# Reordered weight splitting around the norm transposes, and a regrouped token gather for the expert passes

A Trainium2 kernel in raw Bass, reviewed for correctness before it was run.

## The reference

~~~python
import math
import jax, jax.numpy as jnp
from jax import lax
import numpy as np
D_MODEL = 1024
BATCH = 1
SEQ = 256
DEPTH = 2
CHUNK = 64
HEAD_DIM = 64
ATT_HEADS = 8
ATT_KV_HEADS = 2
ATT_GROUP = ATT_HEADS // ATT_KV_HEADS
WINDOW = 128
WIN_CHUNKS = WINDOW // CHUNK
RET_HEADS = 4
RET_QK_DIM = 64
RET_V_DIM = 128
D_ATT = ATT_HEADS * HEAD_DIM
D_KV = ATT_KV_HEADS * HEAD_DIM
D_RQK = RET_HEADS * RET_QK_DIM
D_RET = RET_HEADS * RET_V_DIM
D_MIX = D_ATT + D_RET
D_IN = D_ATT + 2 * D_KV + 2 * D_RQK + 2 * D_RET
SPLIT_POINTS = [D_ATT, D_ATT + D_KV, D_ATT + 2 * D_KV, D_ATT + 2 * D_KV + D_RQK,
                D_ATT + 2 * D_KV + 2 * D_RQK, D_ATT + 2 * D_KV + 2 * D_RQK + D_RET]
N_BUCKETS = 32
MAX_DISTANCE = 128
D_FF = 2816
N_EXPERTS = 8
TOP_K = 2
N_DENSE = (DEPTH + 1) // 2
N_MOE = DEPTH // 2
EPS = 1e-6
NEG = -1e30
kernel_name = "hybrid_swa_sink_retention_moe_block"
f32 = jnp.float32
def rms_norm(x, g):
    xf = x.astype(f32)
    y = xf * lax.rsqrt(jnp.mean(xf * xf, axis=-1, keepdims=True) + EPS) * g.astype(f32)
    return y.astype(x.dtype)
def t5_bucket(rel):
    nb = N_BUCKETS // 2
    max_exact = nb // 2
    side = jnp.where(rel > 0, nb, 0)
    n = jnp.abs(rel)
    large = max_exact + (jnp.log(jnp.maximum(n, 1).astype(f32) / max_exact)
                         / math.log(MAX_DISTANCE / max_exact) * (nb - max_exact)).astype(jnp.int32)
    large = jnp.minimum(large, nb - 1)
    return side + jnp.where(n < max_exact, n, large)
def window_sink_attention(q, k, v, bias, sinks):
    B, S, _ = q.shape
    nc = S // CHUNK
    W = WIN_CHUNKS * CHUNK
    qc = q.reshape(B, nc, CHUNK, ATT_KV_HEADS, ATT_GROUP, HEAD_DIM)
    def window(t):
        tc = t.reshape(B, nc, CHUNK, ATT_KV_HEADS, HEAD_DIM)
        tp = jnp.pad(tc, ((0, 0), (WIN_CHUNKS - 1, 0), (0, 0), (0, 0), (0, 0)))
        return jnp.concatenate([tp[:, w:w + nc] for w in range(WIN_CHUNKS)], axis=2)
    kw, vw = window(k), window(v)
    s = jnp.einsum('bcqgrd,bckgd->bgrcqk', qc, kw).astype(f32) * (HEAD_DIM ** -0.5)
    s = s + bias.reshape(ATT_KV_HEADS, ATT_GROUP, 1, CHUNK, W).astype(f32)
    slot_chunk = (jnp.arange(nc)[:, None] - (WIN_CHUNKS - 1)
                  + jnp.arange(W)[None, :] // CHUNK)
    valid = slot_chunk >= 0
    s = jnp.where(valid[:, None, :], s, NEG)
    sink = sinks.reshape(ATT_KV_HEADS, ATT_GROUP, 1, 1, 1).astype(f32)
    m = jnp.maximum(jnp.max(s, axis=-1, keepdims=True), sink)
    p = jnp.exp(s - m)
    p = p / (jnp.sum(p, axis=-1, keepdims=True) + jnp.exp(sink - m))
    o = jnp.einsum('bgrcqk,bckgd->bcqgrd', p.astype(v.dtype), vw)
    return o.reshape(B, S, D_ATT)
def rotate_every_two(x):
    x1 = x[..., 0::2]
    x2 = x[..., 1::2]
    return jnp.stack([-x2, x1], axis=-1).reshape(x.shape)
def gated_retention(q, k, v, g):
    B, S, _ = q.shape
    nc = S // CHUNK
    dt = q.dtype
    q = q.reshape(B, S, RET_HEADS, RET_QK_DIM)
    k = k.reshape(B, S, RET_HEADS, RET_QK_DIM)
    v = v.reshape(B, S, RET_HEADS, RET_V_DIM)
    angle = 1.0 / (10000.0 ** jnp.linspace(0.0, 1.0, RET_QK_DIM // 2, dtype=f32))
    angle = jnp.repeat(angle, 2)
    theta = jnp.arange(S, dtype=f32)[:, None] * angle[None, :]
    sin = jnp.sin(theta)[:, None, :].astype(dt)
    cos = jnp.cos(theta)[:, None, :].astype(dt)
    q = q * cos + rotate_every_two(q) * sin
    k = (k * cos + rotate_every_two(k) * sin) * (RET_QK_DIM ** -0.5)
    log_gamma = jnp.log(1.0 - 2.0 ** (-5.0 - jnp.arange(RET_HEADS, dtype=f32)))
    n = jnp.arange(CHUNK, dtype=f32)
    diff = n[:, None] - n[None, :]
    inner_decay = jnp.where(diff >= 0, jnp.exp(log_gamma[:, None, None] * jnp.maximum(diff, 0.0)),
                            0.0).astype(dt)
    key_decay = jnp.exp(log_gamma[:, None] * (CHUNK - 1 - n)[None, :]).astype(dt)
    query_decay = jnp.exp(log_gamma[:, None] * (n + 1)[None, :]).astype(dt)
    chunk_decay = jnp.exp(log_gamma * CHUNK).astype(dt)
    qc = q.reshape(B, nc, CHUNK, RET_HEADS, RET_QK_DIM)
    kc = k.reshape(B, nc, CHUNK, RET_HEADS, RET_QK_DIM)
    vc = v.reshape(B, nc, CHUNK, RET_HEADS, RET_V_DIM)
    s = jnp.einsum('bcnhd,bcmhd->bchnm', qc, kc) * inner_decay
    inner = jnp.einsum('bchnm,bcmhe->bcnhe', s, vc)
    kv = jnp.einsum('bcmhd,hm,bcmhe->bchde', kc, key_decay, vc)
    def step(state, kv_c):
        return state * chunk_decay[None, :, None, None] + kv_c, state
    _, prev = lax.scan(step, jnp.zeros_like(kv[:, 0]), jnp.moveaxis(kv, 1, 0))
    cross = jnp.einsum('bcnhd,hn,cbhde->bcnhe', qc, query_decay, prev)
    o = (inner + cross).reshape(B, S, RET_HEADS, RET_V_DIM).astype(f32)
    o = o * lax.rsqrt(jnp.mean(o * o, axis=-1, keepdims=True) + EPS)
    o = o.reshape(B, S, D_RET) * jax.nn.silu(g.astype(f32))
    return o.astype(dt)
def swiglu(h, w_gate, w_up, w_down):
    return (jax.nn.silu(h @ w_gate) * (h @ w_up)) @ w_down
def moe_swiglu(h, router_w, w_gate, w_up, w_down):
    logits = (h @ router_w).astype(f32)
    top_val, top_idx = lax.top_k(logits, TOP_K)
    top_w = jax.nn.softmax(top_val, axis=-1)
    gates = jnp.sum(jax.nn.one_hot(top_idx, N_EXPERTS, dtype=f32) * top_w[..., None], axis=-2)
    y = jnp.zeros_like(h)
    for e in range(N_EXPERTS):
        y = y + gates[..., e:e + 1].astype(h.dtype) * swiglu(h, w_gate[e], w_up[e], w_down[e])
    return y
def setup_inputs(seed: int = 0) -> dict:
    key = jax.random.key(seed)
    ks = jax.random.split(key, 16)
    nrm = lambda k, shape, scale: jax.random.normal(k, shape, f32) * scale
    return {
        "x": nrm(ks[0], (BATCH, SEQ, D_MODEL), 1.0),
        "ln_mix": 1.0 + nrm(ks[1], (DEPTH, D_MODEL), 0.02),
        "w_in": nrm(ks[2], (DEPTH, D_MODEL, D_IN), D_MODEL ** -0.5),
        "w_out": nrm(ks[3], (DEPTH, D_MIX, D_MODEL), D_MIX ** -0.5),
        "rel_bias_table": nrm(ks[4], (N_BUCKETS, ATT_HEADS), 0.5),
        "sinks": nrm(ks[5], (DEPTH, ATT_HEADS), 1.0),
        "ln_ffn": 1.0 + nrm(ks[6], (DEPTH, D_MODEL), 0.02),
        "ffn_w_gate": nrm(ks[7], (N_DENSE, D_MODEL, D_FF), D_MODEL ** -0.5),
        "ffn_w_up": nrm(ks[8], (N_DENSE, D_MODEL, D_FF), D_MODEL ** -0.5),
        "ffn_w_down": nrm(ks[9], (N_DENSE, D_FF, D_MODEL), D_FF ** -0.5),
        "router_w": nrm(ks[10], (N_MOE, D_MODEL, N_EXPERTS), D_MODEL ** -0.5),
        "exp_w_gate": nrm(ks[11], (N_MOE, N_EXPERTS, D_MODEL, D_FF), D_MODEL ** -0.5),
        "exp_w_up": nrm(ks[12], (N_MOE, N_EXPERTS, D_MODEL, D_FF), D_MODEL ** -0.5),
        "exp_w_down": nrm(ks[13], (N_MOE, N_EXPERTS, D_FF, D_MODEL), D_FF ** -0.5),
        "ln_final": 1.0 + nrm(ks[14], (D_MODEL,), 0.02),
    }
def reference(x, ln_mix, w_in, w_out, rel_bias_table, sinks, ln_ffn, ffn_w_gate, ffn_w_up,
              ffn_w_down, router_w, exp_w_gate, exp_w_up, exp_w_down, ln_final):
    W = WIN_CHUNKS * CHUNK
    rel = (jnp.arange(W)[None, :] - (WIN_CHUNKS - 1) * CHUNK
           - jnp.arange(CHUNK)[:, None])
    bias = jnp.transpose(rel_bias_table[t5_bucket(rel)], (2, 0, 1))
    for l in range(DEPTH):
        h = rms_norm(x, ln_mix[l])
        proj = h @ w_in[l]
        aq, ak, av, rq, rk, rv, rg = jnp.split(proj, SPLIT_POINTS, axis=-1)
        ya = window_sink_attention(aq, ak, av, bias, sinks[l])
        yr = gated_retention(rq, rk, rv, rg)
        x = x + (jnp.concatenate([ya, yr], axis=-1) @ w_out[l]).astype(x.dtype)
        h = rms_norm(x, ln_ffn[l])
        if l % 2 == 0:
            i = l // 2
            y = swiglu(h, ffn_w_gate[i], ffn_w_up[i], ffn_w_down[i])
        else:
            i = l // 2
            y = moe_swiglu(h, router_w[i], exp_w_gate[i], exp_w_up[i], exp_w_down[i])
        x = x + y.astype(x.dtype)
    return rms_norm(x, ln_final)
_drawn_inputs = setup_inputs
def setup_inputs(seed=0):
    import zlib
    import numpy as np
    out = dict(_drawn_inputs(seed))
    spreads = {}
    factors = {'sinks': 3.158, 'ln_final': 2.878}
    for name, (base, spread) in spreads.items():
        noise = np.random.default_rng([zlib.crc32(name.encode()), seed]).standard_normal(out[name].shape)
        drawn = base * np.exp(spread * noise) if base else spread * noise
        out[name] = __import__('jax').numpy.asarray(drawn.astype(out[name].dtype))
    for name, factor in factors.items():
        out[name] = (out[name] * factor).astype(out[name].dtype)
    return out
~~~

## The kernel before

This version passed the check below.

Parts that the change does not touch are left out, as marked.

~~~python
from contextlib import ExitStack
import numpy as np
import concourse.bass as bass
from concourse import mybir
F32 = mybir.dt.float32
F32R = mybir.dt.float32r
I32 = mybir.dt.int32
ALU = mybir.AluOpType
ACT = mybir.ActivationFunctionType
AX = mybir.AxisListType.X
P = 128
SEQ, D_MODEL, DEPTH = 256, 1024, 2
TT = SEQ // P
DK = D_MODEL // P
CHUNK, HEAD_DIM = 64, 64
NCH = SEQ // CHUNK
ATT_HEADS, KV_HEADS = 8, 2
PAIRS = ATT_HEADS // 2
RET_HEADS, RET_V = 4, 128
D_ATT = ATT_HEADS * HEAD_DIM
D_IN = 2304
COL_K, COL_V = 512, 640
COL_RQ, COL_RV, COL_RG = 768, 1280, 1792
N_BUCKETS, MAX_DISTANCE = 32, 128
D_FF = 2816
N_EXPERTS = 8
EPS = 1e-6
NEG = -1e30
REL = 192
UNIT = 2048
PIECE = UNIT // 2
RING = 11
HIGHS, LOWS = 6, 3
IN_N = 256
IN_UNITS = D_IN // IN_N
OUT_UNITS = DK // 2
FC = 256
NJ = D_FF // FC
FT = D_FF // P
GU_UNITS = 2 * NJ
DOWN_UNITS = FT // 2
FFN_UNITS = GU_UNITS + DOWN_UNITS
FFN_PIECES = 2 * FFN_UNITS
GU_PIECES = 2 * GU_UNITS
MIX_UNITS = IN_UNITS + OUT_UNITS
MIX_PIECES = 2 * MIX_UNITS
FRONT_UNITS = 2 * MIX_UNITS + FFN_UNITS
FRONT_PIECES = 2 * FRONT_UNITS
IN_PIECES = 2 * IN_UNITS
PROB_TURN, RET_TURN, ATT_OUT, RET_OUT, YR_TURN = 12, 13, 14, 17, 20
RET_SCORE = {15: (0, 1), 16: (2, 3)}
SPREAD_BANKS = (4, 5, 2, 3)
C_ID, C_IOTA, C_TRI, C_ONE, C_DEC = 0, 128, 256, 384, 512
C_COS = C_DEC + RET_HEADS * 256
C_SIN = C_COS + TT * 64
C_RANK = C_SIN + TT * 64
C_FOLD = C_RANK + TT * N_EXPERTS
C_ALL = C_FOLD + N_EXPERTS
CHOSEN = 1000.0
# ... lines 60 to 67 left out
def constants():
# ... lines 69 to 74 left out
    c[0:2 * N_EXPERTS, C_FOLD:C_FOLD + N_EXPERTS] = np.tile(np.eye(N_EXPERTS), (2, 1))
# ... lines 76 to 82 left out
    sign = np.tile([-1.0, 1.0], 32)
# ... lines 84 to 108 left out
def trunk(nc, x, ln_mix, w_in, w_out, rel_bias_table, sinks, ln_ffn, ffn_w_gate, ffn_w_up, ffn_w_down,
          router_w, exp_w_gate, exp_w_up, exp_w_down, ln_final, consts, buckets, out):
    with ExitStack() as ctx:
        def sb(name, shape, dt=F32):
            return ctx.enter_context(nc.sbuf_tensor(name, shape, dt))
        def sem(name):
            return ctx.enter_context(nc.semaphore(name))
# ... lines 116 to 186 left out
        psum = ctx.enter_context(nc.psum_tensor("psum", [P, 8, 512], F32))
# ... lines 188 to 195 left out
        def proj_bank(layer, u, t):
            return 4 + (2 * u + t + 2 * layer) % 4
        def xg_lo(t, k):
            return (aT_hi, aT_lo)[t][:, k, P:2 * P]
        ident = cst[:, C_ID:C_ID + P]
# ... lines 201 to 203 left out
        skew = nc.dram_tensor("skew", [ATT_HEADS, 64, REL], F32, kind="Internal").ap()
# ... lines 205 to 275 left out
        def high_part(act, p):
# ... lines 277 to 280 left out
            if p >= HIGHS:
                act.wait_ge(piece_used, p - HIGHS + 1)
            nc.scalar.activation(high_slot(p), raw_piece((p // 2) % RING, p % 2), ACT.Copy).then_inc(hi_made, 1)
        def low_part(eng, p, pool):
# ... lines 285 to 287 left out
            if p >= LOWS:
                eng.wait_ge(piece_used, p - LOWS + 1)
            eng.tensor_tensor(low_slot(p), raw_piece((p // 2) % RING, p % 2),
                              high_slot(p).bitcast(F32), ALU.subtract).then_inc((lo_vec, lo_pool)[pool], 1)
        def high_part_e(act, i, q):
# ... lines 293 to 295 left out
            if q % 2 == 0:
                act.wait_ge(raw_landed[slot], e_total[slot] * i + (front_total[slot] + e_landed[q // 2]))
            act.wait_ge(piece_used, FFN_PIECES * i + (FRONT_PIECES + q - HIGHS + 1))
            nc.scalar.activation(w_hi[:, q % HIGHS, :], raw_piece(slot, q % 2), ACT.Copy).then_inc(hi_made, 1)
        def low_part_e(eng, i, q, pool):
            if q >= FFN_PIECES or by_pool(q) != pool:
                return
            eng.wait_ge(hi_made, FFN_PIECES * i + (FRONT_PIECES + q + 1))
            eng.wait_ge(piece_used, FFN_PIECES * i + (FRONT_PIECES + q - LOWS + 1))
            eng.tensor_tensor(w_lo[:, q % LOWS, :], raw_piece(e_slot[q // 2], q % 2),
                              w_hi[:, q % HIGHS, :].bitcast(F32), ALU.subtract).then_inc((lo_vec, lo_pool)[pool], 1)
        block = ctx.enter_context(nc.Block())
        @block.sync
        def _(sp):
            def load(kind, slot, u, gate, up, down):
                if kind == "gu":
                    j, half = u // 2, u % 2
                    dst = raw[:, slot, :].rearrange("p (k g n) -> p k g n", k=4, g=2)
                    for g, w in enumerate((gate, up)):
                        src = w[half * 4 * P:(half + 1) * 4 * P, j * FC:(j + 1) * FC]
                        sp.dma_start(dst[:, :, g, :], src.rearrange("(k p) n -> p k n", p=P)).then_inc(raw_landed[slot], 16)
                else:
                    dst = raw[:, slot, :].rearrange("p (k n) -> p k n", k=2)
                    src = down[u * 2 * P:(u + 1) * 2 * P, :]
                    sp.dma_start(dst, src.rearrange("(k p) n -> p k n", p=P)).then_inc(raw_landed[slot], 16)
            def load_x(h):
                cols = slice(512 * h, 512 * (h + 1))
# ... lines 323 to 327 left out
            for u, (kind, layer, v) in enumerate(front):
# ... lines 329 to 342 left out
                if kind == "in":
                    dst = raw[:, slot, :].rearrange("p (k n) -> p k n", k=DK)
                    src = w_in[layer, :, v * IN_N:(v + 1) * IN_N]
                    sp.dma_start(dst, src.rearrange("(k p) n -> p k n", p=P)).then_inc(raw_landed[slot], 16)
                elif kind == "out":
                    load("down", slot, v, None, None, w_out[layer])
                else:
                    load(kind, slot, v, ffn_w_gate[0], ffn_w_up[0], ffn_w_down[0])
            def load_expert(i, e):
                for m in range(FFN_UNITS):
# ... lines 353 to 364 left out
                    if m < GU_UNITS:
                        j, hf = m // 2, m % 2
                        dst = raw[:, slot, :].rearrange("p (k g n) -> p k g n", k=4, g=2)
                        for g, w in enumerate((exp_w_gate, exp_w_up)):
                            src = w[0, bass.ds(e, 1), hf * 4 * P:(hf + 1) * 4 * P, j * FC:(j + 1) * FC]
                            sp.dma_start(dst[:, :, g, :], src.rearrange("e (k p) n -> p (e k) n", p=P)).then_inc(raw_landed[slot], 16)
                    else:
                        u = m - GU_UNITS
                        dst = raw[:, slot, :].rearrange("p (k n) -> p k n", k=2)
                        src = exp_w_down[0, bass.ds(e, 1), u * 2 * P:(u + 1) * 2 * P, :]
                        sp.dma_start(dst, src.rearrange("e (k p) n -> p (e k) n", p=P)).then_inc(raw_landed[slot], 16)
            with sp.Fori(0, N_EXPERTS) as i:
                load_expert(i, i)
# ... lines 378 to 389 left out
        def _(pool):
            pool.dma_start(sink_all[:], sinks.rearrange("l h -> (l h)").partition_broadcast(P)).then_inc(sinks_landed, 16)
            pool.dma_start(rw_sb[:], router_w[0].rearrange("(k p) e -> p k e", p=P)).then_inc(rw_landed, 16)
            def rope(layer, part):
                u = 3 + part
                pool.wait_ge(proj_act, IN_UNITS * layer + u + 1)
# ... lines 396 to 399 left out
                for t in range(TT):
# ... lines 401 to 404 left out
                    sin = cst[:, C_SIN + 64 * t:C_SIN + 64 * (t + 1)].unsqueeze(1).to_broadcast([P, 4, 64])
                    pool.tensor_tensor(dst, src, cos, ALU.mult).then_inc(pool_links, 1)
                    pool.tensor_tensor(tmp[:, :, 0::2], src[:, :, 1::2], sin[:, :, 0::2], ALU.mult).then_inc(pool_links, 1)
                    pool.tensor_tensor(tmp[:, :, 1::2], src[:, :, 0::2], sin[:, :, 1::2], ALU.mult).then_inc(pool_links, 1)
                    done = TT * (2 * layer + part) + t + 1
                    pool.wait_ge(pool_links, 3 * done)
                    pool.tensor_tensor(dst, dst, tmp, ALU.add).then_inc(roped, 1)
                    pool.wait_ge(roped, done)
            low = lambda p: low_part(pool, p, True)
# ... lines 414 to 416 left out
            for layer in range(DEPTH):
                for s in range(MIX_PIECES):
# ... lines 419 to 426 left out
                    if layer == 1 and s == RET_OUT:
                        pool.wait_ge(att_done, 2)
                        pool.dma_start(gain[:], ln_ffn[1].partition_broadcast(P)).then_inc(gain_landed, 16)
                    low(first + s + LOWS)
                first += MIX_PIECES
                if layer == 0:
                    for s in range(FFN_PIECES):
                        low(first + s + LOWS)
                    first += FFN_PIECES
            pool.wait_ge(gain_landed, 16)
            pool.wait_ge(x_added, 12)
# ... lines 438 to 440 left out
            for t in range(TT):
                pool.wait_ge(xg_hi_made, t + 1)
                pool.tensor_tensor((aT_hi, aT_lo)[t][:, :, P:2 * P], xg[:, t, :].rearrange("p (k d) -> p k d", d=P),
                                   xg_hi[:, t, :].bitcast(F32).rearrange("p (k d) -> p k d", d=P), ALU.subtract).then_inc(xg_lo_made, 1)
            pool.wait_ge(xg_made, TT)
            pool.dma_start(gain[:], ln_final.partition_broadcast(P)).then_inc(gain_landed, 16)
            pool.wait_ge(route_ready, 1)
            n = pool.value_load(passes_i[0:1, 0:1], min_val=1, max_val=2)
            with pool.Fori(0, n * N_EXPERTS) as i:
                for q in range(FFN_PIECES):
                    low_part_e(pool, i, q, True)
        @block.scalar
        def _(act):
            high = lambda p: high_part(act, p)
            act.dma_start(cst[:, 0:P], consts[:, 0:P]).then_inc(i_landed, 16)
            act.dma_start(gain_rows[2 * DK:4 * DK, :], ln_ffn.rearrange("l (k d) -> (l k) d", d=P)).then_inc(g_landed, 16)
# ... lines 457 to 466 left out
            def norm_root(n):
                act.wait_ge(var_made, n + 1)
                nc.scalar.activation(rstd[:, 1, :], rstd[:, 0, :], ACT.Sqrt).then_inc(root_made, 1)
            def turned_high(n, tiles=range(DK)):
                for k in tiles:
                    if k % 2 == 0:
                        act.wait_ge(h_turned, 4 * n + k // 2 + 1)
                    nc.scalar.activation(aT_hi[:, k, :], turned(n, k), ACT.Copy, scale=gain_of(n, k)).then_inc(h_hi, 1)
            act.wait_ge(gain_turned, 1)
            nc.scalar.activation(gain_col[:], psum[:, 7, 2 * REL:2 * REL + 4 * DK], ACT.Copy).then_inc(gain_ready, 1)
            act.wait_ge(gain_ready, 1)
            first = 0
            for layer in range(DEPTH):
                n = 2 * layer
                turned_high(n, range(4))
                if layer == 0:
                    high(0)
                turned_high(n, range(4, DK))
                if layer == 0:
                    high(1)
                    act.wait_ge(rows_done, 1)
                    for b in range(2):
                        nc.scalar.activation(bias_rows[:, 2 * b:2 * b + 2, :], psum[:, 6 + b, 0:2 * REL].rearrange("p (k r) -> p k r", k=2),
                                             ACT.Copy).then_inc(rows_out, 1)
                    for p in range(2, HIGHS):
                        high(p)
                norm_squares(n)
                norm_root(n)
                for s in range(MIX_PIECES):
                    if s < IN_PIECES and s % 2 == 1:
                        u = s // 2
                        act.wait_ge(rstd_made, n + 1)
# ... lines 499 to 521 left out
                            nc.scalar.activation(probT[:, c, :], bank(c), ACT.Copy).then_inc(probT_act, 1)
                    if s == RET_TURN:
                        act.wait_ge(r_turned, 2 * layer + 1)
                        nc.scalar.activation(qk_ret[:, :, 0:P], bank(2).rearrange("p (k t) -> p k t", k=4), ACT.Copy).then_inc(r_ready, 1)
                    if s == 17:
                        act.wait_ge(piece_used, first + IN_PIECES)
                        act.wait_ge(att_done, layer + 1)
                        for t in range(TT):
                            nc.scalar.activation(aT_hi[:, 0:4, t * P:(t + 1) * P], bank(t).rearrange("p (k t) -> p k t", k=4),
                                                 ACT.Copy).then_inc(ya_hi, 1)
                    if layer == 0 and s == 21:
                        act.wait_ge(rw_landed, 16)
                        nc.scalar.activation(rw_parts[:, :, 0:N_EXPERTS], rw_sb[:], ACT.Copy).then_inc(rw_split, 1)
                    if s == 9:
                        high(first + 8 + HIGHS)
                    if s != 8:
                        high(first + s + HIGHS)
                    if s == 17:
                        act.wait_ge(proj_act, IN_UNITS * (layer + 1))
                        act.wait_ge(proj_vec, IN_UNITS * (layer + 1))
                        for t in range(TT):
                            g = proj[:, t, COL_RG:COL_RG + 512]
                            nc.scalar.activation(g, g, ACT.Silu).then_inc(swished, 1)
                        act.wait_ge(r_out, TT * (layer + 1))
                        for t in range(TT):
                            nc.scalar.activation(o_sq[:, t, :], bank(2 + t), ACT.Square).then_inc(r_squared, 1)
                    if s == 18:
                        act.wait_ge(rvar_made, layer + 1)
                        nc.scalar.activation(rroot[:], rvar[:], ACT.Sqrt).then_inc(rroot_made, 1)
                    if s == YR_TURN:
                        act.wait_ge(yr_turned, layer + 1)
                        for t in range(TT):
                            nc.scalar.activation(aT_hi[:, 4:8, t * P:(t + 1) * P], bank(t).rearrange("p (k t) -> p k t", k=4),
                                                 ACT.Copy).then_inc(yr_hi, 1)
                first += MIX_PIECES
                n = 2 * layer + 1
                turned_high(n)
                if layer == 1:
                    break
                norm_squares(n)
                norm_root(n)
                def dense_high(j):
                    act.wait_ge(hid_turned, j + 1)
                    nc.scalar.activation(hdT_hi[:, 2 * j:2 * j + 2, :], bank(4 + j % 2).rearrange("p (k t) -> p k t", k=2),
                                         ACT.Copy).then_inc(hidT_hi, 1)
                for s in range(FFN_PIECES):
                    j = s // 4
                    if s < GU_PIECES and s % 4 == 3:
                        act.wait_ge(rstd_made, n + 1)
                        for t in range(TT):
                            act.wait_ge(piece_used, first + 4 * j + 4)
                            if j >= 1:
                                act.wait_ge(hid_turned, j)
                            nc.scalar.activation(hid_d[:, t, :], psum[:, (2 * j + t) % 4, 0:FC], ACT.Silu,
                                                 scale=rstd[:, 2, t:t + 1]).then_inc(gate_made, 1)
                    if s % 4 == 1 and 1 <= j <= NJ:
                        dense_high(j - 1)
                    high(first + s + HIGHS)
                first += FFN_PIECES
            norm_squares(3)
            norm_root(3)
            for t in range(TT):
                act.wait_ge(xg_made, t + 1)
                nc.scalar.activation(xg_hi[:, t, :], xg[:, t, :], ACT.Copy).then_inc(xg_hi_made, 1)
            act.wait_ge(gap_made, 1)
            nc.scalar.activation(rc[4][:], rc[3][:], ACT.Exp).then_inc(e2_made, 1)
            act.wait_ge(route_ready, 1)
            n_pass = act.value_load(passes_i[0:1, 0:1], min_val=1, max_val=2)
            def gather_high(i):
                act.wait_ge(gathered, i + 1)
                for b in range(2):
                    ins = nc.scalar.activation(aT_hi[:, 4 * b:4 * b + 4, 0:P], bank(2 + b).rearrange("p (k t) -> p k t", k=4), ACT.Copy)
                    ins.then_inc(g_hi, 1)
            def output_high(i):
                act.wait_ge(piece_used, FFN_PIECES * i + FRONT_PIECES)
                for b in range(2):
                    nc.scalar.activation(oe_hi[:, 512 * b:512 * (b + 1)], bank(6 + b), ACT.Copy).then_inc(oe_hi_made, 1)
            with act.Fori(0, n_pass * N_EXPERTS) as i:
                nc.scalar.activation(table_first[:], ssum[:, 0:1], ACT.Silu)
                for q in range(HIGHS):
                    if q == 2:
                        gather_high(i)
                    if q == HIGHS - 1:
                        act.wait_ge(banks_cleared, 1)
                        output_high(i)
                    high_part_e(act, i, q)
                for q in range(FFN_PIECES):
                    j = q // 4
                    if q < GU_PIECES and q % 4 == 3:
                        act.wait_ge(piece_used, FFN_PIECES * i + (FRONT_PIECES + 4 * j + 4))
                        if j == 0:
                            act.wait_ge(rstd_e_made, i + 1)
                        if j >= 2:
                            act.wait_ge(e_turned, NJ * i + (j - 1))
                        nc.scalar.activation(hid_e[:, j % 2, :], psum[:, j % 2, 0:FC], ACT.Silu, scale=rstd_e[:]).then_inc(e_gate, 1)
                    if q % 4 == 1 and 1 <= j <= NJ:
                        act.wait_ge(e_turned, NJ * i + j)
                        nc.scalar.activation(heT_hi[:, 2 * (j - 1):2 * j, :], psum[:, 4 + (j - 1) % 2, 0:256].rearrange("p (k t) -> p k t", k=2),
                                             ACT.Copy).then_inc(e_hi, 1)
                    if q == 9:
                        act.wait_ge(pick_turned, i + 1)
                        nc.scalar.activation(put[:], psum[:, 2, 0:TT * P], ACT.Copy).then_inc(put_ready, 1)
                    high_part_e(act, i, q + HIGHS)
            output_high(n_pass * N_EXPERTS)
            nc.scalar.activation(table_first[:], rstd[:, 0, 0:1], ACT.Sqrt)
# ... lines 627 to 633 left out
        def _(dve):
            link = Chain(dve, vec_links)
            low = lambda p: low_part(dve, p, False)
            def factor(var, root, scratch, fac):
                link(dve.reciprocal(fac, root))
# ... lines 639 to 645 left out
            def norm_factor(n):
                dve.wait_ge(root_made, n + 1)
                factor(rstd[:, 0, :], rstd[:, 1, :], newton[:, 0, 0:2], rstd[:, 2, :]).then_inc(rstd_made, 1)
                dve.wait_ge(rstd_made, n + 1)
            def turned_low(n, tiles=range(DK)):
                for k in tiles:
                    dve.wait_ge(h_hi, DK * n + (k | 1) + 1)
                    dve.scalar_tensor_tensor(out=aT_lo[:, k, :], in0=turned(n, k), scalar=gain_of(n, k), in1=aT_hi[:, k, :].bitcast(F32),
                                             op0=ALU.mult, op1=ALU.subtract).then_inc(h_lo, 1)
            def add_to_x(n, banks, last):
                for half in range(2):
                    for t in range(TT):
                        if 2 * half + t < 3:
                            dve.wait_ge(product_out, 3 * n + 2 * half + t + 1)
                        else:
                            dve.wait_ge(piece_used, last + 1)
                        xs = x_sb[:, t, 512 * half:512 * (half + 1)]
                        dve.tensor_tensor(xs, bank(banks[2 * t + half]), xs, ALU.add).then_inc(x_added, 1)
            dve.wait_ge(t_landed, 32)
            dve.tensor_copy(table_rows[:], table_sb[:].unsqueeze(2).to_broadcast([N_BUCKETS, ATT_HEADS, 64])).then_inc(rows_ready, 1)
            dve.wait_ge(gain_ready, 1)
            first = 0
            for layer in range(DEPTH):
                n = 2 * layer
                turned_low(n, range(4))
                if layer == 0:
                    low(0)
                turned_low(n, range(4, DK))
                if layer == 0:
                    low(1)
                    low(2)
                    dve.wait_ge(sinks_landed, 16)
                    for h in range(2):
                        rows = slice(64 * h, 64 * h + 64)
                        src = sink_all[rows, :].rearrange("p (l k h) -> p l k h", l=DEPTH, h=2)[:, :, :, h]
                        link(dve.tensor_copy(sinkc[rows, :, :], src))
                norm_var(n)
                norm_factor(n)
                for s in range(MIX_PIECES):
                    if s < IN_PIECES and s % 2 == 1:
                        u = s // 2
                        dve.wait_ge(rstd_made, n + 1)
# ... lines 688 to 692 left out
                        dve.tensor_scalar(proj[:, 1, u * IN_N:(u + 1) * IN_N], psum[:, proj_bank(layer, u, 1), 0:IN_N],
                                          rstd[:, 2, 1:2], None, ALU.mult).then_inc(proj_vec, 1)
                    if layer == 0 and s == 21:
                        dve.wait_ge(rw_split, 1)
                        dve.tensor_tensor(rw_parts[:, :, N_EXPERTS:], rw_sb[:], rw_parts[:, :, 0:N_EXPERTS].bitcast(F32),
# ... lines 698 to 705 left out
                    if s == 7:
                        dve.wait_ge(bias_landed, 32)
                        dve.wait_ge(pad_ready, layer + 1)
                        for c in range(NCH):
                            lo = 64 if c == 0 else 0
                            dve.wait_ge(scored, NCH * layer + c + 1)
                            link(dve.scalar_tensor_tensor(
# ... lines 713 to 733 left out
                    if s == RET_TURN:
                        dve.wait_ge(r_turned, 2 * layer + 2)
                        dve.tensor_copy(qk_ret[:, :, P:2 * P], bank(3).rearrange("p (k t) -> p k t", k=4)).then_inc(r_ready, 1)
                    if s in RET_SCORE:
                        for h in RET_SCORE[s]:
                            dve.wait_ge(r_scored, RET_HEADS * layer + h + 1)
                            dec = cst[:, C_DEC + 256 * h:C_DEC + 256 * (h + 1)]
                            dve.tensor_tensor(s_ret[:, h, 0:256], psum[:, 2 + h % 2, 0:256], dec, ALU.mult).then_inc(r_decayed, 1)
                            dve.tensor_tensor(s_ret[:, h, 256:384], psum[:, 2 + h % 2, 256:384], dec[:, 0:P], ALU.mult).then_inc(r_decayed, 1)
                    if s == 17:
                        for t in range(TT):
                            dve.wait_ge(ya_hi, TT * layer + t + 1)
                            ya = slice(t * P, (t + 1) * P)
                            dve.tensor_tensor(aT_lo[:, 0:4, ya], bank(t).rearrange("p (k t) -> p k t", k=4),
                                              aT_hi[:, 0:4, ya].bitcast(F32), ALU.subtract).then_inc(ya_lo, 1)
                    low(first + s + LOWS)
                    if s == 17:
                        for t in range(TT):
                            dve.wait_ge(r_squared, TT * layer + t + 1)
                            link(dve.tensor_reduce(rsum[:, 4 * t:4 * t + 4], o_sq[:, t, :].rearrange("p (h e) -> p h e", e=RET_V), AX, ALU.add))
                        dve.tensor_scalar(rvar[:], rsum[:], 1.0 / RET_V, EPS, ALU.mult, ALU.add).then_inc(rvar_made, 1)
                        dve.wait_ge(swished, TT * (layer + 1))
                        for t in range(TT):
                            g = proj[:, t, COL_RG:COL_RG + 512]
                            link(dve.tensor_tensor(g, bank(2 + t), g, ALU.mult))
                    if s == 18:
                        dve.wait_ge(rroot_made, layer + 1)
                        link(factor(rvar[:], rroot[:], newton[:, 1, :], rfac[:]))
                        for t in range(TT):
                            g = proj[:, t, COL_RG:COL_RG + 512].rearrange("p (h e) -> p h e", e=RET_V)
                            r = rfac[:, 4 * t:4 * t + 4].unsqueeze(2).to_broadcast([P, RET_HEADS, RET_V])
                            dve.tensor_tensor(g, g, r, ALU.mult).then_inc(yr_made, 1)
                    if s == YR_TURN:
                        for t in range(TT):
                            dve.wait_ge(yr_hi, TT * layer + t + 1)
                            yr = slice(t * P, (t + 1) * P)
                            dve.tensor_tensor(aT_lo[:, 4:8, yr], bank(t).rearrange("p (k t) -> p k t", k=4),
                                              aT_hi[:, 4:8, yr].bitcast(F32), ALU.subtract).then_inc(yr_lo, 1)
                first += MIX_PIECES
                add_to_x(2 * layer, (4, 5, 6, 7), first - 1)
                turned_low(2 * layer + 1)
                if layer == 1:
                    break
                n = 1
                norm_var(n)
                norm_factor(n)
                for s in range(FFN_PIECES):
                    j = s // 4
                    if s < GU_PIECES and s % 4 == 3:
                        for t in range(TT):
                            dve.wait_ge(gate_made, 2 * j + t + 1)
                            dve.scalar_tensor_tensor(out=hid_d[:, t, :], in0=psum[:, (2 * j + t) % 4, FC:2 * FC], scalar=rstd[:, 2, t:t + 1],
                                                     in1=hid_d[:, t, :], op0=ALU.mult, op1=ALU.mult).then_inc(hid_made, 1)
                    if s % 4 == 1 and 1 <= j <= NJ:
                        dve.wait_ge(hidT_hi, j)
                        cols = slice(2 * (j - 1), 2 * j)
                        dve.tensor_tensor(hdT_lo[:, cols, :], bank(4 + (j - 1) % 2).rearrange("p (k t) -> p k t", k=2),
                                          hdT_hi[:, cols, :].bitcast(F32), ALU.subtract).then_inc(hidT_lo, 1)
                    low(first + s + LOWS)
                first += FFN_PIECES
                add_to_x(1, (6, 7, 2, 3), first - 1)
            link.also(dve.memset(mask3[:, 2 * N_EXPERTS:], 0.0))
            link.also(dve.memset(posx[:, :, 16:17], -1.0))
            link(dve.memset(gatex[:, :, 0:1], 0.0))
            dve.wait_ge(router_done, 1)
            dve.tensor_copy(lgT[:], psum[0:2 * N_EXPERTS, 6, 0:SEQ]).then_inc(lgT_out, 1)
            norm_var(3)
            dve.wait_ge(logits_done, 1)
            lg = psum[:, 4, 0:TT * N_EXPERTS].rearrange("p (t e) -> p t e", t=TT)
            order = cst[:, C_RANK:C_RANK + TT * N_EXPERTS].rearrange("p (t e) -> p t e", t=TT)
            hot1, hot2, rest, tmp, gates = (buf[:] for buf in rt)
            mask = mask3[:, 0:TT * N_EXPERTS].rearrange("p (t e) -> p t e", t=TT)
            top1, col, top2, gap, e2, total, part1, part2, diff = (buf[:] for buf in rc)
            def wide(c):
# ... lines 808 to 826 left out
            def mark_slots(i):
                for t in range(TT):
                    slot = posx[:, t, i:i + 1] if isinstance(i, int) else posx[:, t, bass.ds(i, 1)]
                    dve.tensor_scalar(pick[:, t, :], iota, slot, None, ALU.is_equal).then_inc(picked, 1)
            def gather_low(i):
                for b in range(2):
# ... lines 833 to 906 left out
        def _(pe):
            def turn(dst, src):
                return pe.matmul(dst, src, ident, is_transpose=True, start=True, stop=True, skip_group_check=True)
            def mm(dst, a, b, start, stop):
                return pe.matmul(dst, a, b, start=start, stop=stop, skip_group_check=True)
            def turn_h(n):
                for half in range(2):
# ... lines 914 to 922 left out
                    if n == 0 and half == 0:
                        pe.wait_ge(g_landed, 32)
                        pe.matmul(psum[:, 7, 2 * REL:2 * REL + 4 * DK], gain_rows[:], ident[0:4 * DK, 0:4 * DK], is_transpose=True,
                                  start=True, stop=True, skip_group_check=True).then_inc(gain_turned, 1)
            def piece(p, products, i=None, each=False):
                r = p if i is not None else p - FRONT_PIECES
                high, low = w_hi[:, r % HIGHS, :], w_lo[:, r % LOWS, :]
                if i is None:
                    pe.wait_ge(hi_made, p + 1)
                else:
                    pe.wait_ge(hi_made, FFN_PIECES * i + (FRONT_PIECES + p + 1))
                for dst, hi, lo, cols, start, stop in products:
                    mm(dst, hi, high[:, cols], start, False)
# ... lines 936 to 948 left out
            for layer in range(DEPTH):
# ... lines 950 to 1074 left out
                for s in range(FFN_PIECES):
                    j = s // 4
                    if s < GU_PIECES:
# ... lines 1078 to 1089 left out
                        piece(first + s, prods)
                    else:
                        ft = s - GU_PIECES
                        if ft == 0:
# ... lines 1094 to 1103 left out
                        piece(first + s, prods, each=ft == FT - 1)
                    if s % 4 == 1 and 1 <= j <= NJ:
                        pe.wait_ge(hid_made, 2 * j)
                        if j >= 3:
# ... lines 1108 to 1113 left out
                        ins.then_inc(hid_turned, 1)
                first += FFN_PIECES
            pe.wait_ge(rw_split, 2)
            router = psum[0:2 * N_EXPERTS, 6, 0:SEQ]
            for k in range(DK):
                pe.wait_ge(h_hi, 3 * DK + k + 1)
                mm(router, rw_parts[:, k, :], aT_hi[:, k, :], k == 0, False)
                pe.wait_ge(h_lo, 3 * DK + k + 1)
                ins = mm(router, rw_parts[:, k, :], aT_lo[:, k, :], False, k == DK - 1)
            ins.then_inc(router_done, 1)
            pe.wait_ge(lgT_out, 1)
            pe.wait_ge(c_landed, 16)
            for t in range(TT):
                ins = mm(psum[:, 4, t * N_EXPERTS:(t + 1) * N_EXPERTS], lgT[:, t * P:(t + 1) * P],
                         cst[0:2 * N_EXPERTS, C_FOLD:C_FOLD + N_EXPERTS], True, True)
            ins.then_inc(logits_done, 1)
            pe.wait_ge(mask_made, 1)
            mm(psum[:, 5, 0:24], tri, mask3[:], True, False)
            mm(psum[:, 5, 8:24], ones, mask3[:, 0:16], False, False)
            mm(psum[:, 5, 16:24], ones, mask3[:, 0:8], False, True).then_inc(ranked, 1)
            def gather(count):
                pe.wait_ge(picked, count)
                for t in range(TT):
                    mm(psum[:, 5, 300:301], pick[:, t, :].bitcast(F32), rstd[:, 2, t:t + 1], t == 0, t == TT - 1)
                for k in range(DK):
                    dst = psum[:, 2 + k // 4, (k % 4) * P:(k % 4 + 1) * P]
                    for t in range(TT):
                        mm(dst, xg_hi[:, t, k * P:(k + 1) * P], pick[:, t, :], t == 0, False)
                        ins = mm(dst, xg_lo(t, k), pick[:, t, :], False, t == TT - 1)
                ins.then_inc(gathered, 1)
            def spread_out(i):
                pe.wait_ge(oe_hi_made, 2 * i + 2)
                pe.wait_ge(oe_lo_made, 2 * i + 2)
                for t in range(TT):
                    for half in range(2):
                        cols = slice(512 * half, 512 * (half + 1))
                        b = SPREAD_BANKS[2 * t + half]
                        mm(bank(b), put[:, t * P:(t + 1) * P], oe_hi[:, cols], True, False)
                        mm(bank(b), put[:, t * P:(t + 1) * P], oe_lo[:, cols], False, True).then_inc(spread, 1)
            pe.wait_ge(rstd_made, 4)
            pe.wait_ge(xg_lo_made, TT)
            gather(2)
            pe.wait_ge(put_cleared, 3)
            for b in range(2):
                ins = mm(bank(6 + b), put[:, 0:P], oe_hi[:, 512 * b:512 * (b + 1)], True, True)
            ins.then_inc(banks_cleared, 1)
            pe.wait_ge(route_ready, 1)
            n_pass = pe.value_load(passes_i[0:1, 0:1], min_val=1, max_val=2)
            with pe.Fori(0, n_pass * N_EXPERTS) as i:
                pe.wait_ge(g_hi, 2 * i + 2)
                pe.wait_ge(g_lo, 2 * i + 2)
                for q in range(FFN_PIECES):
                    j = q // 4
                    if q < GU_PIECES:
                        if q % 4 == 0 and j >= 2:
                            pe.wait_ge(e_hid, NJ * i + (j - 1))
                        prods = []
# ... lines 1171 to 1174 left out
                        piece(q, prods, i=i)
                    else:
                        ft = q - GU_PIECES
                        if ft % 2 == 0:
# ... lines 1179 to 1185 left out
                    if q == 2:
                        spread_out(i)
                    if q % 4 == 1 and 1 <= j <= NJ:
                        pe.wait_ge(e_hid, NJ * i + j)
                        if j == 1:
# ... lines 1191 to 1197 left out
                    if q == 9:
                        for t in range(TT):
                            ins = turn(psum[:, 2, t * P:(t + 1) * P], pick[:, t, :].bitcast(F32))
                        ins.then_inc(pick_turned, 1)
                    if q == 56:
# ... lines 1203 to 1207 left out
_INS = ["x", "ln_mix", "w_in", "w_out", "rel_bias_table", "sinks", "ln_ffn", "ffn_w_gate", "ffn_w_up", "ffn_w_down",
        "router_w", "exp_w_gate", "exp_w_up", "exp_w_down", "ln_final"]
def kernel(**inputs):
# ... lines 1211 to 1216 left out
    args = [nc.dram_tensor(name, a.shape, mybir.dt.from_np(a.dtype), kind="ExternalInput").ap() for name, a in arrays.items()]
    out = nc.dram_tensor("out", (1, SEQ, D_MODEL), F32, kind="ExternalOutput").ap()
# ... lines 1219 to 1222 left out
~~~

## The change

The change shortens the waits at stage boundaries. The high and low weight splits that used to close a stage are placed between the two halves of the next transposed-activation evacuation, so that the first four tiles reach TensorE sooner. The expert gather runs all its products with the high token parts first and waits for `xg_lo_made` only before the low-part products. TensorE can then start gathering while GpSimd is still producing the low parts.

~~~diff
--- before.py
+++ after.py
@@ -478,10 +478,9 @@
             first = 0
             for layer in range(DEPTH):
                 n = 2 * layer
                 turned_high(n, range(4))
-                if layer == 0:
-                    high(0)
+                high(0 if layer == 0 else first - 1 + HIGHS)
                 turned_high(n, range(4, DK))
                 if layer == 0:
                     high(1)
                     act.wait_ge(rows_done, 1)
@@ -533,9 +532,9 @@
                         act.wait_ge(rw_landed, 16)
                         nc.scalar.activation(rw_parts[:, :, 0:N_EXPERTS], rw_sb[:], ACT.Copy).then_inc(rw_split, 1)
                     if s == 9:
                         high(first + 8 + HIGHS)
-                    if s != 8:
+                    if s not in (8, MIX_PIECES - 1):
                         high(first + s + HIGHS)
                     if s == 17:
                         act.wait_ge(proj_act, IN_UNITS * (layer + 1))
                         act.wait_ge(proj_vec, IN_UNITS * (layer + 1))
@@ -554,9 +553,11 @@
                             nc.scalar.activation(aT_hi[:, 4:8, t * P:(t + 1) * P], bank(t).rearrange("p (k t) -> p k t", k=4),
                                                  ACT.Copy).then_inc(yr_hi, 1)
                 first += MIX_PIECES
                 n = 2 * layer + 1
-                turned_high(n)
+                turned_high(n, range(4))
+                high(first - 1 + HIGHS)
+                turned_high(n, range(4, DK))
                 if layer == 1:
                     break
                 norm_squares(n)
                 norm_root(n)
@@ -575,9 +576,10 @@
                             nc.scalar.activation(hid_d[:, t, :], psum[:, (2 * j + t) % 4, 0:FC], ACT.Silu,
                                                  scale=rstd[:, 2, t:t + 1]).then_inc(gate_made, 1)
                     if s % 4 == 1 and 1 <= j <= NJ:
                         dense_high(j - 1)
-                    high(first + s + HIGHS)
+                    if s < FFN_PIECES - 1:
+                        high(first + s + HIGHS)
                 first += FFN_PIECES
             norm_squares(3)
             norm_root(3)
             for t in range(TT):
@@ -667,10 +669,9 @@
             first = 0
             for layer in range(DEPTH):
                 n = 2 * layer
                 turned_low(n, range(4))
-                if layer == 0:
-                    low(0)
+                low(0 if layer == 0 else first - 1 + LOWS)
                 turned_low(n, range(4, DK))
                 if layer == 0:
                     low(1)
                     low(2)
@@ -745,9 +746,10 @@
                             dve.wait_ge(ya_hi, TT * layer + t + 1)
                             ya = slice(t * P, (t + 1) * P)
                             dve.tensor_tensor(aT_lo[:, 0:4, ya], bank(t).rearrange("p (k t) -> p k t", k=4),
                                               aT_hi[:, 0:4, ya].bitcast(F32), ALU.subtract).then_inc(ya_lo, 1)
-                    low(first + s + LOWS)
+                    if s < MIX_PIECES - 1:
+                        low(first + s + LOWS)
                     if s == 17:
                         for t in range(TT):
                             dve.wait_ge(r_squared, TT * layer + t + 1)
                             link(dve.tensor_reduce(rsum[:, 4 * t:4 * t + 4], o_sq[:, t, :].rearrange("p (h e) -> p h e", e=RET_V), AX, ALU.add))
@@ -770,9 +772,11 @@
                             dve.tensor_tensor(aT_lo[:, 4:8, yr], bank(t).rearrange("p (k t) -> p k t", k=4),
                                               aT_hi[:, 4:8, yr].bitcast(F32), ALU.subtract).then_inc(yr_lo, 1)
                 first += MIX_PIECES
                 add_to_x(2 * layer, (4, 5, 6, 7), first - 1)
-                turned_low(2 * layer + 1)
+                turned_low(2 * layer + 1, range(4))
+                low(first - 1 + LOWS)
+                turned_low(2 * layer + 1, range(4, DK))
                 if layer == 1:
                     break
                 n = 1
                 norm_var(n)
@@ -788,9 +792,10 @@
                         dve.wait_ge(hidT_hi, j)
                         cols = slice(2 * (j - 1), 2 * j)
                         dve.tensor_tensor(hdT_lo[:, cols, :], bank(4 + (j - 1) % 2).rearrange("p (k t) -> p k t", k=2),
                                           hdT_hi[:, cols, :].bitcast(F32), ALU.subtract).then_inc(hidT_lo, 1)
-                    low(first + s + LOWS)
+                    if s < FFN_PIECES - 1:
+                        low(first + s + LOWS)
                 first += FFN_PIECES
                 add_to_x(1, (6, 7, 2, 3), first - 1)
             link.also(dve.memset(mask3[:, 2 * N_EXPERTS:], 0.0))
             link.also(dve.memset(posx[:, :, 16:17], -1.0))
@@ -1134,13 +1139,16 @@
             def gather(count):
                 pe.wait_ge(picked, count)
                 for t in range(TT):
                     mm(psum[:, 5, 300:301], pick[:, t, :].bitcast(F32), rstd[:, 2, t:t + 1], t == 0, t == TT - 1)
-                for k in range(DK):
-                    dst = psum[:, 2 + k // 4, (k % 4) * P:(k % 4 + 1) * P]
-                    for t in range(TT):
-                        mm(dst, xg_hi[:, t, k * P:(k + 1) * P], pick[:, t, :], t == 0, False)
-                        ins = mm(dst, xg_lo(t, k), pick[:, t, :], False, t == TT - 1)
+                for part in range(2):
+                    for k in range(DK):
+                        dst = psum[:, 2 + k // 4, (k % 4) * P:(k % 4 + 1) * P]
+                        for t in range(TT):
+                            tokens = xg_lo(t, k) if part else xg_hi[:, t, k * P:(k + 1) * P]
+                            ins = mm(dst, tokens, pick[:, t, :], part == 0 and t == 0, part == 1 and t == TT - 1)
+                    if part == 0:
+                        pe.wait_ge(xg_lo_made, TT)
                 ins.then_inc(gathered, 1)
             def spread_out(i):
                 pe.wait_ge(oe_hi_made, 2 * i + 2)
                 pe.wait_ge(oe_lo_made, 2 * i + 2)
@@ -1150,9 +1158,9 @@
                         b = SPREAD_BANKS[2 * t + half]
                         mm(bank(b), put[:, t * P:(t + 1) * P], oe_hi[:, cols], True, False)
                         mm(bank(b), put[:, t * P:(t + 1) * P], oe_lo[:, cols], False, True).then_inc(spread, 1)
             pe.wait_ge(rstd_made, 4)
-            pe.wait_ge(xg_lo_made, TT)
+            pe.wait_ge(xg_hi_made, TT)
             gather(2)
             pe.wait_ge(put_cleared, 3)
             for b in range(2):
                 ins = mm(bank(6 + b), put[:, 0:P], oe_hi[:, 512 * b:512 * (b + 1)], True, True)
~~~

## The check

The check is the build for the chip, then a run in the instruction-level simulator with its race detector on. The run must end, and the outputs must be finite and agree with the reference within bounds. The ways it can end:

A. it passes
B. a data race: two accesses to the same memory (SBUF, PSUM or DRAM) that nothing orders, a PSUM bank conflict among them
C. a semaphore race: a wait that different increments can meet, or an increment or clear that is not ordered with a wait and can change what the wait sees
D. deadlock or hang: instructions wait on each other for ever, whether the build finds the cycle, the simulator stops, or the run times out
E. NaN or inf turns up in an output or on the way
F. wrong values: finite, but they differ from the reference by more than the check allows
G. a read of memory that was never written or still holds another tile's data, or an access out of bounds
H. the build refuses the kernel: no space, an operand or instruction that the hardware rules do not allow, or a check of the builder such as low-precision accumulation
I. the chip stops the program with an error

## The review, before the run

**Order of split pieces.** `MIX_PIECES` is 26, `FFN_PIECES` 66 and `FRONT_PIECES` 118.
- Layer 0 used to call `high(31)` at s = 25. It now calls `high(first - 1 + HIGHS)` with `first` = 26, again piece 31, before FFN s = 0 asks for 32.
- The FFN's skipped s = 65 was piece 97. Layer 1 asks for `92 - 1 + 6` = 97.
- The VectorE lows are 28 and 94, also unchanged and in order.
- The layer 1 tail calls `high(123)` and `low(120)`, which the old code also called.

`hi_made` and `lo_vec` therefore keep their counts and their meaning.

**Deadlock.** `high(31)` now follows four `turned_high(1)` tiles. Those need `h_turned`, which needs `x_added`, which needs pieces up to 25. TensorE first wants piece 31 at FFN s = 5, and the high parts of pieces 26 to 30 are already made. VectorE's `low(28)` waits for `piece_used` 26, which `add_to_x` has already awaited. GpSimd may wait longer at `low(31)`, but nothing before the transposes depends on that. No cycle is found.

**Reuse of `aT_hi`.** The `piece_used` wait inside `high(31)` used to precede `turned_high(1)`. The `h_turned` wait still orders the overwrite, because TensorE issues the transposes after piece 25 and completes in order. The old n = 3 path already relied on this, since `high(123)` lies past the last front piece.

**Gather waits.** `xg_hi_made` ≥ 2 precedes the high products, and `xg_lo_made` ≥ 2 precedes the low ones. Nothing that GpSimd waits for before the low parts, `router_done` and `xg_hi_made` among it, needs the gather, so no cycle forms. Repeating the constant wait inside the hardware loop is harmless. `gathered` still rises once per call, on the last matmul.

**Gather accumulation: the least trusted place.** `dst = psum[:, 2 + k // 4, (k % 4) * P:(k % 4 + 1) * P]` puts four fp32 groups of 128 columns in one 2 KiB bank: k = 0..3 in bank 2 and k = 4..7 in bank 3. Each group begins with `part == 0 and t == 0` as its start flag. The Trainium skill's "PSUM — Partial Sum Buffer" page says that a start clears the written-bits of the whole bank over the quadrants written, leaving the data. A later matmul without start overwrites wherever the bit is clear.

The old loop finished all four matmuls of one k before starting the next, so a later clear hit only finished sums. The new loop leaves every group open across the part boundary. In bank 2:

1. k = 0 starts, and its two high products are summed into columns 0–127.
2. The starts of k = 1, 2 and 3 each clear the bank's bits. After part 0 only columns 384–511 (k = 3) have their bits set.
3. In part 1, the t = 0 low product for k = 0 has start False and finds its bits clear. It overwrites the high sum, and t = 1 then adds to that low product. The same happens for k = 1 and 2.
4. k = 3 keeps its bits and accumulates correctly.

Bank 3 repeats this: k = 4, 5 and 6 lose their high sums and k = 7 survives. Six of the eight 128-wide blocks of each gathered token hold only the float32r rounding residual.

`skip_group_check=True` in `mm` removes any builder objection to interleaved groups, if the builder has one. All accesses are ordered, so the race detector has nothing to report.

**Effect on the output.** `gather_high` copies these banks into `aT_hi` for the expert gate and up products. About three quarters of each token vector is nearly zero there. `rstd_e` comes from the normal factor gathered through bank 5, so it does not rescale the loss. Routing uses the separate router product and is correct. Every expert pass thus yields finite but grossly wrong outputs, which are added to `x` before the final norm. The call inside the loop has the same defect.

**Other numerics.** The high/low decomposition is otherwise unchanged. Shapes and dtypes of the gather operands are the same as before.

Chances: A 6, B 3, C 1, D 2, E 1, F 85, G 1, H 1, I 0.

Forecast: F.

## The result

The version gave wrong values.

~~~text
output 0 (1, 256, 1024): relative error 3.134e-01 (under 2e-2 is asked for); farthest at (0, 222, 413): -1.442976474761963 for 3.110434055328369
~~~

## The repair

A later version passed the same check. Against the failing version:

~~~diff
--- before.py
+++ after.py
@@ -1139,19 +1139,20 @@
             def gather(count):
                 pe.wait_ge(picked, count)
                 for t in range(TT):
                     mm(psum[:, 5, 300:301], pick[:, t, :].bitcast(F32), rstd[:, 2, t:t + 1], t == 0, t == TT - 1)
                 for part in range(2):
                     for k in range(DK):
                         dst = psum[:, 2 + k // 4, (k % 4) * P:(k % 4 + 1) * P]
                         for t in range(TT):
                             tokens = xg_lo(t, k) if part else xg_hi[:, t, k * P:(k + 1) * P]
-                            ins = mm(dst, tokens, pick[:, t, :], part == 0 and t == 0, part == 1 and t == TT - 1)
+                            first_one, last_one = part == t == k % 4 == 0, part == t == 1 and k % 4 == 3
+                            ins = mm(dst, tokens, pick[:, t, :], first_one, last_one)
                     if part == 0:
                         pe.wait_ge(xg_lo_made, TT)
                 ins.then_inc(gathered, 1)
             def spread_out(i):
                 pe.wait_ge(oe_hi_made, 2 * i + 2)
                 pe.wait_ge(oe_lo_made, 2 * i + 2)
                 for t in range(TT):
                     for half in range(2):
                         cols = slice(512 * half, 512 * (half + 1))
~~~

## Why

The fault is in `gather`. It lies in the new loop order together with the start flag `part == 0 and t == 0`.

The destination `psum[:, 2 + k // 4, (k % 4) * P:(k % 4 + 1) * P]` places four sums of 128 fp32 columns in one 2 KiB bank. Blocks k = 0 to 3 share bank 2, and k = 4 to 7 share bank 3. The Trainium skill's "PSUM — Partial Sum Buffer" page says that a starting matmul clears the written-bits of the whole bank in the quadrants it writes and leaves the data. A matmul without start adds where the bit is set and overwrites where it is clear. The output here covers 128 partitions, so every start clears all four quadrants.

The old code nested the parts inside `for k in range(DK)`. All four matmuls of a block ran before the next block started, so a later clear met only finished sums.

The new code runs the high products of all eight blocks first. In bank 2:

1. Block 0 starts and sums two high products in columns 0 to 127.
2. Blocks 1, 2 and 3 start in turn, and each clears the bank's bits. When part 0 ends, only columns 384 to 511 (block 3) have their bits set.
3. In part 1, the t = 0 low product of block 0 has start False, finds clear bits and overwrites the high sum. The t = 1 product adds to that. Blocks 1 and 2 fare the same.
4. Block 3 keeps its bits and accumulates as intended.

Bank 3 loses the high sums of blocks 4, 5 and 6 and keeps block 7. Six of the eight blocks of each gathered token hold only `xg` minus `xg_hi`, which is a rounding residual. `gather_high` copies these banks into `aT_hi`, and the expert products are computed from them. The residual stream up to the expert passes and the router do not depend on the gathered sums. The output is therefore finite and partly right, which agrees with a relative error of 3.134e-01. The gate and up products sum over all eight blocks and the down projection mixes their results, so the farthest element at (0, 222, 413) does not point to one block.

The repair keeps the loop order and changes only the flags. `part == t == k % 4 == 0` is a chained comparison, true only for part 0, t = 0 and k = 0 or 4. Each bank is thus cleared once per call of `gather`, by the first matmul that the call issues into it. The first matmul of each other block has start False, finds clear bits and overwrites. Every later product finds its bit set and adds. The four blocks occupy disjoint columns, as this idiom requires. This cures the fault.

The new `last_one` moves the stop flag to the last matmul of each bank. The same page gives the flag for the last matmul of a group no observable effect on hardware, so on a chip `first_one` is the part that matters. The two flags were not tried apart (not run).

The moved `high(...)` and `low(...)` calls, the split `turned_high` and `turned_low` ranges, and the `xg_hi_made` and `xg_lo_made` waits all stand unchanged in the passing version. They have nothing to do with the failure.

No run shows the content of banks 2 and 3 after the gather, and the figure 3.134e-01 has not been derived from the lost blocks. What ties the error to these lines is the accumulation rule and a repair confined to the two flags.

## On a chip

The fault would do the same harm on a trn2 chip: six of eight feature blocks would lose their high sums, and the kernel would finish with wrong numbers and no error. This rests on the Trainium skill's "PSUM — Partial Sum Buffer" page, which reports as measured that a second starting matmul in a bank and quadrant makes the first open group overwrite its partial sum. The kernel itself is shown only in the simulator.

## The review in hindsight

The review was right in letter, place and mechanism. The deciding step was to map `dst` to banks, four blocks each, and then to ask which groups were still open when the next start was issued: "The new loop leaves every group open across the part boundary." Following the bits of block 0 through both parts then gave the count of six lost blocks, and the repair changes that start condition, along with the stop flag.

It also cleared the moved splits by computing piece numbers (31, 97, 28, 94) before and after. The repair bears this out, since those lines stay as they were.

One statement goes further than the printed text. The review says `skip_group_check=True` "removes any builder objection to interleaved groups", but only the name of that argument is shown. The run does agree that nothing objected before the values were compared.

## What to carry to other kernels

When a change reorders a loop of accumulating matmuls, list the groups that share a PSUM bank and check whether any is still open when another issues its start flag. A start clears the written-bits of the whole bank over the quadrants written, so flags that were right for finished groups can become wrong for interleaved ones. If groups on disjoint columns must be interleaved, on trn2 put the start only on the first matmul that the round issues in each bank and quadrant, check that it covers every quadrant the other groups write and that no older group there is still open, and let the others overwrite on clear bits. With `skip_group_check=True`, as in this kernel, expect finite wrong values rather than an error.
